# A change to a kernel

A Trainium2 kernel in raw Bass. Each change is traced through the code before it is run; then its result is given, and at the end why.

## The inputs

From the reference program:

~~~python
D_MODEL = 1024
BATCH = 1
SEQ = 512
DEPTH = 2
DEC_BATCH = 8
DEC_SEQ = 8
PAST_LEN = 1024
PAGE_SIZE = 128
N_A_LAYERS = DEPTH // 2
N_B_LAYERS = DEPTH - N_A_LAYERS
D_FF = 2816
CONV_WIDTH = 31
CONV_INNER = D_MODEL
GROUPS = ((128, 1), (512, 4), (2048, 16))
N_GROUPS = 3
HEADS_PER_GROUP = 8
HEAD_DIM = 64
ATTN_WIDTH = HEADS_PER_GROUP * HEAD_DIM
Q_WIDTH = N_GROUPS * ATTN_WIDTH
KV_WIDTH = N_GROUPS * 2 * ATTN_WIDTH
N_BUCKETS = 32
MAX_DISTANCE = 2048
QBLOCK = 128
EPS = 1e-6
NEG_INF = -1e30
kernel_name = "yoco_conformer_dilated_attn_step"
_drawn_inputs = setup_inputs
def setup_inputs(seed: int = 0) -> dict:
    key = jax.random.key(seed)
    ks = jax.random.split(key, 24)
    def nrm(k, shape, scale):
        return jax.random.normal(k, shape, jnp.float32) * scale
    def buf(w):
        return min(w, PAST_LEN)
    kvshape = (2, HEADS_PER_GROUP, HEAD_DIM)
    return {
        "x_prompt": nrm(ks[0], (BATCH, SEQ, D_MODEL), 1.0),
        "x_sample": nrm(ks[1], (DEC_BATCH, DEC_SEQ, D_MODEL), 1.0),
        "state_conv": nrm(ks[2], (N_A_LAYERS, DEC_BATCH, CONV_WIDTH - 1, CONV_INNER), 0.5),
        "cache_kv_w128": nrm(ks[3], (DEC_BATCH, buf(GROUPS[0][0])) + kvshape, 1.0),
        "cache_kv_w512": nrm(ks[4], (DEC_BATCH, buf(GROUPS[1][0])) + kvshape, 1.0),
        "cache_kv_w2048": nrm(ks[5], (DEC_BATCH, buf(GROUPS[2][0])) + kvshape, 1.0),
        "norms": 1.0 + nrm(ks[6], (DEPTH, 3, D_MODEL), 0.02),
        "ffn_w_in": nrm(ks[7], (DEPTH, 2, D_MODEL, 2 * D_FF), D_MODEL ** -0.5),
        "ffn_w_out": nrm(ks[8], (DEPTH, 2, D_FF, D_MODEL), D_FF ** -0.5),
        "conv_w_pw1": nrm(ks[9], (N_A_LAYERS, D_MODEL, 2 * CONV_INNER), D_MODEL ** -0.5),
        "conv_b_pw1": nrm(ks[10], (N_A_LAYERS, 2 * CONV_INNER), 0.02),
        "conv_w_dw": nrm(ks[11], (N_A_LAYERS, CONV_WIDTH, CONV_INNER), CONV_WIDTH ** -0.5),
        "conv_b_dw": nrm(ks[12], (N_A_LAYERS, CONV_INNER), 0.02),
        "conv_ln_g": 1.0 + nrm(ks[13], (N_A_LAYERS, CONV_INNER), 0.02),
        "conv_ln_b": nrm(ks[14], (N_A_LAYERS, CONV_INNER), 0.02),
        "conv_w_pw2": nrm(ks[15], (N_A_LAYERS, CONV_INNER, D_MODEL), CONV_INNER ** -0.5),
        "conv_b_pw2": nrm(ks[16], (N_A_LAYERS, D_MODEL), 0.02),
        "norm_kv": 1.0 + nrm(ks[17], (D_MODEL,), 0.02),
        "w_kv": nrm(ks[18], (D_MODEL, KV_WIDTH), D_MODEL ** -0.5),
        "attn_w_q": nrm(ks[19], (N_B_LAYERS, D_MODEL, Q_WIDTH), D_MODEL ** -0.5),
        "attn_w_o": nrm(ks[20], (N_B_LAYERS, ATTN_WIDTH, D_MODEL), ATTN_WIDTH ** -0.5),
        "rel_bias": nrm(ks[21], (N_BUCKETS, N_GROUPS * HEADS_PER_GROUP), 0.5),
        "norm_final": 1.0 + nrm(ks[22], (D_MODEL,), 0.02),
    }
def setup_inputs(seed=0):
    import zlib
    import numpy as np
    out = dict(_drawn_inputs(seed))
    spreads = {}
    factors = {'conv_ln_g': 4.029,
     'conv_ln_b': 4.637,
     'conv_b_pw2': 2.859,
     'norm_kv': 8.162,
     'norm_final': 8.045}
    for name, (base, spread) in spreads.items():
        noise = np.random.default_rng([zlib.crc32(name.encode()), seed]).standard_normal(out[name].shape)
        drawn = base * np.exp(spread * noise) if base else spread * noise
        out[name] = __import__('jax').numpy.asarray(drawn.astype(out[name].dtype))
    for name, factor in factors.items():
        out[name] = (out[name] * factor).astype(out[name].dtype)
    return out
~~~

## The kernel

This version passes the check below. Parts that the changes do not touch are left out, as marked.

~~~python
import concourse.bass as bass
from concourse import mybir
import numpy as np
f32, f32r = mybir.dt.float32, mybir.dt.float32r
ALU, ACT, AX = mybir.AluOpType, mybir.ActivationFunctionType, mybir.AxisListType
P = 128
D, FF, SEQ, NB, NT = 1024, 2816, 512, 8, 8
SMP = NB * NT
TOK = SEQ + SMP
HALF = TOK // 2
KD, KF = D // P, FF // P
CW = 31
CD = 3
CP = KD - CD
NQ, NS = 4, 8
# ... lines 16 to 26 left out
R_LEN = R0_LEN + 2 * R1_LEN
PW2_PAIR = (0, 2, 1, 2, 0, 1, 0, 1)
R_PIECE = ((0, 512), (512, 1024), (R_LEN - 510, R_LEN))
T0W = SEQ + 3
C1, C2, C0, CN = 0, 512, 1024, 1152
SC = CN + 3 * NT
# ... lines 33 to 36 left out
CB = {ph: sum(CHUNKS[x] for x in _W_PHASES[:n]) for n, ph in enumerate(_W_PHASES)}
# ... lines 38 to 40 left out
BLK = 4 * P
# ... lines 42 to 61 left out
    count, place = [0, 0, 0], {}
# ... lines 63 to 93 left out
    one = np.zeros((33, R_LEN), np.float32)
    def put(col, ok, dist):
        one[np.where(ok, bucket(np.where(ok, dist, 0)), 32), col] = 1.0
# ... lines 97 to 151 left out
    count, place = dict(act=0, dve=0), {}
    for q, (what, engine) in enumerate(order):
        count[engine] += 1
        place[what] = (q, engine, count[engine])
# ... lines 156 to 160 left out
        self.engine, self.sem, self.n, self.i, self.per = engine, sem, 0, None, 0
# ... lines 162 to 164 left out
    def wait(self, back=0):
        at = self.n - back
# ... lines 167 to 172 left out
def trunk_program(nc, I, O):
    sb0 = (nc.sbuf_usable_end - nc.sbuf_bytes_remaining + 63) // 64 * 64
    at = [sb0]
    def place(name, shape, dt=f32):
        t = nc.alloc_sbuf_tensor_at(name, shape, dt, offset=at[0])
        at[0] += (int(np.prod(shape[1:])) * 4 + 31) // 32 * 32
        return t
# ... lines 180 to 182 left out
    w_at = at[0]
# ... lines 184 to 195 left out
    at[0] = rstd_at
    hSa = place("hSa", [P, 4, P], f32r)
    at[0] = ta_at
    junk = place("junk", [P, D])
    at[0] = ta_at
    hSb = place("hSb", [P, 4, P], f32r)
    at[0] = keep
# ... lines 203 to 205 left out
    def region(*what):
        at[0] = A0
        got = [place(*w) for w in what]
        assert at[0] <= A_END, (what, at[0] - A0)
        return got
    A_END = nc.sbuf_usable_end
    at[0] = w_at
    wst = place("wst", [P, 4, 8 * P])
    at[0] = w_at + 10 * BLK * 4
    wHL = place("wHL", [P, 2, 2, 8 * P], f32r)
    wH, wL = wHL[:, :, 0, :], wHL[:, :, 1, :]
    at[0] = w_at + 4 * BLK * 4
    hlA = place("hlA", [P, 3, 2, BLK], f32r)
    at[0] = w_at + 4 * BLK * 4
    oWA = place("oWA", [P, 2 * NU * P], f32r)
    RAW = 10
    at[0] = w_at + RAW * BLK * 4
    raws = place("raws", [P, 3, 4 * BLK])
    hlS, cs = region(("hlS", [P, 4, 2, BLK], f32r), ("cs", [P, 6, HALF]))
    assert at[0] <= A0 + 12 * BLK * 4
    px = (cs[:, 0:2], cs[:, 2:4])
    sum_rows = cs[0:64, 4:6].rearrange("p a b -> p (a b)")[:, 0:TOK - 2 * P]
    at[0] = A0
    oWB = place("oWB", [P, 2 * NU * P], f32r)
    oW = (oWA, oWB)
    at[0] = A0 + 12 * BLK * 4
# ... lines 232 to 234 left out
    assert at[0] <= A_END
    at[0] = C0_ + (2 * NU - 2) * TOK * 4
    diag = place("diag", [P, TT, P])
    assert at[0] <= A_END
    at[0] = sb0 + KD * TOK * 4
    tM = place("tM", [P, 4, KD // 2, 2, HALF], f32r)
    assert at[0] <= w_at
    def terms(skip, many, some):
        at[0] = C0_ + skip
        got = place(f"hM{many}{skip}", [P, many, 4, HALF]), place(f"hW{some}{skip}", [P, some, 4, HALF])
        assert at[0] <= A_END
        return got
    at[0] = C0_
    xr, parR = place("xr", [P, TT, D]), place("parR", [NPAR, D])
    UE = 30 + SEQ + NB * (30 + NT)
    UW = UE + 2
    VW = UE - 2
    stR, ucat, cT, un, wR, wQ, id32 = region(
        ("stR", [120, 2, D]), ("ucat", [P, KD, UW]), ("cT", [P, KD, 2, HALF]),
        ("un", [P, KD, SMP]), ("wR", [P, NQ, KD, NS]), ("wQ", [P, 4, KD, NS]), ("id32", [P, 32]))
    c_at = A_END // 32 * 32 - 2 * KD * TOK * 4
    assert at[0] <= c_at
    at[0] = c_at
    cH, cL = place("cH", [P, KD, 2, HALF], f32r), place("cL", [P, KD, 2, HALF], f32r)
    at[0] = c_at
    uV, dW = place("uV", [P, 2, 4, VW]), place("dW", [P, 2, 4, NS, 32])
    assert at[0] <= c_at + 2 * KD * TOK * 4
    at[0] = A0
    cst = place("cst", [SMP, 2, D])
# ... lines 264 to 282 stand in the diff
        ("qc", [P, 12, 4, P]), ("qTs", [P, 12, SMP]), ("qs", [P, 12, 32]), ("vcA", [P, 9, AW]), ("vcB", [P, 9, AW]),
        ("kc", [P, 9, AW]), ("kin", [P, 12, P]), ("vinA", [P, 12, P]), ("bTA", [P, 2, T0W + 2 * P]))
    at[0] = A0 + (12 * 4 * P + 12 * SMP + 12 * 32 + 2 * 9 * AW) * 4
    oH, oL = place("oH", [P, PAIRS, 2, HALF], f32r), place("oL", [P, PAIRS, 2, HALF], f32r)
    after_o = at[0]
    TERMS = {0: terms((TT * D + D) * 4, 2, 2), 1: terms(0, 2, 1), 2: terms(2 * TT * AW * 4, 4, 2),
             3: terms(after_o - C0_, 2, 2)}
    H0 = sb0 + KD * TOK * 4
    PW = T0W + 2 * P
    at[0] = H0
    sPA, sPB, sS, pT, oT = (place("sPA", [P, 2, PW + 1]), place("sPB", [P, 2, PW + 1]), place("sS", [P, SC]),
# ... lines 294 to 296 left out
    assert at[0] <= w_at
    sbias, kTs, kT, vinB, bTB = (place("sbias", [P, SC]), place("kTs", [P, PAIRS, SC]), place("kT", [P, 2, 12, P]),
                                 place("vinB", [P, 12, P]), place("bTB", [P, 2, PW]))
    assert at[0] <= w_at + 22 * BLK * 4
    sP, vc, vin, bT = (sPA, sPB), (vcA, vcB), (vinA, vinB), (bTA, bTB)
    rstd4 = rstd[:].rearrange("p a b -> p (a b)")[:, 0:TOK // 4]
    us = ucat[:, :, 30 + SEQ:UE].rearrange("p k (b t) -> p k b t", b=NB)
# ... lines 304 to 306 left out
    at[0] = H0
    yg, yst = place("yg", [P, KD, 2, HALF]), place("yst", [P, TT, D])
    assert at[0] <= w_at + 4 * BLK * 4
    ps = nc.alloc_psum_tensor("ps", [P, 8, 512], f32)
# ... lines 311 to 326 left out
    sbd = nc.dram_tensor("sbd", (P, SC), f32, kind="Internal").ap()
    kvs = nc.dram_tensor("kvs", (TOK, 6 * AW), f32, kind="Internal").ap()
    kvs3 = kvs.rearrange("t (g x) -> (t g) x", g=3)
    names = """par_in norms_in gain_t gain_ready xa_copied xs_t x_in0 x_in1 bias_in st_in rvec_out sbd_out sbias_in kv_out0 kv_out1 kv_copy cache_copy
        state_copy conv_out y_out w_h w_ready pe_chunk wo_even evac x_ready h_h h_ready
        f_in0 f_in1 f_in2 sums f_h f_ready f_mm fo_mm t_x t_sum t_h t_ready p1_copied c11_out u34_out c22_out
# ... lines 333 to 339 stand in the diff
    S = {n: nc.alloc_semaphore(n) for n in names}
    w_in = [nc.alloc_semaphore(f"w_in{s}") for s in range(4)]
    HB, hn = {}, 0
    for name, k in (("pw1", 8), ("pw2", 8), ("kv", 8), ("q", 8), ("wo", 8)):
        HB[name] = hn
# ... lines 345 to 379 left out
    w_view["pw1"] = I["conv_w_pw1"][0].rearrange("(k p) n -> p k n", p=P)
    w_view["pw2"] = I["conv_w_pw2"][0].rearrange("(k p) n -> p k n", p=P)
    w_view["kv"] = I["w_kv"].rearrange("(k p) n -> p k n", p=P)
    w_view["q"] = I["attn_w_q"][0].rearrange("(k p) n -> p k n", p=P)
    w_view["wo"] = I["attn_w_o"][0].rearrange("(k p) n -> p k n", p=P)
    def chunk_source(sp, ph, i, s):
# ... lines 386 to 390 left out
        if ph in ("pw2", "q"):
# ... lines 392 to 396 left out
    def _(sp):
        xp = I["x_prompt"][0].rearrange("(k p) n -> p k n", p=P)
        xs = I["x_sample"].rearrange("b t n -> (b t) n")
# ... lines 400 to 405 left out
        def parameters():
            sp.dma_start(parR[NORM_KV:NORM_KV + 1, :], I["norm_kv"][None, :]).then_inc(S["par_in"], 16)
            sp.dma_start(parR[NORM_F:NORM_F + 1, :], I["norm_final"][None, :]).then_inc(S["par_in"], 16)
            sp.dma_start(parR[B_PW1:B_PW1 + 2, :], I["conv_b_pw1"].rearrange("a (b n) -> (a b) n", b=2)
                         ).then_inc(S["par_in"], 16)
            for row, name in ((B_DW, "conv_b_dw"), (LN_G, "conv_ln_g"), (LN_B, "conv_ln_b"), (B_PW2, "conv_b_pw2")):
                sp.dma_start(parR[row:row + 1, :], I[name]).then_inc(S["par_in"], 16)
            for a, b in ((W_DW, W_DW + 16), (W_DW + 16, NPAR)):
                sp.dma_start(parR[a:b, :], I["conv_w_dw"][0, a - W_DW:b - W_DW]).then_inc(S["par_in"], 16)
# ... lines 415 to 420 left out
        def load(n, g, j):
            slot, _ = LOAD[n, g, j]
            if j < NU:
                w = I["ffn_w_in"][n // 2, n % 2].rearrange("(k e p) n -> p e k n", p=P, e=2)
                raw, c = blk[:, RAW + 4 * slot:RAW + 4 * slot + 4], (NU * g + j) * P
                for up, rows in enumerate((raw[:, 0:3:2], raw[:, 3:0:-2])):
# ... lines 427 to 429 left out
            else:
                w = I["ffn_w_out"][n // 2, n % 2].rearrange("(k p) n -> p k n", p=P)
# ... lines 432 to 434 left out
        def loads(n):
            for t in range(SEGS * (NU + KD)):
                g, j = divmod(t, NU + KD)
                if t < 3:
                    if n:
                        sp.wait_ge(S["f_ready"], split_no(n - 1, 1, "out", KD - 1))
                        if t:
                            ph = ("", "pw2", "kv", "wo")[n]
                            sp.wait_ge(S["pe_chunk"], CB[ph] + CHUNKS[ph] - 2 + t)
# ... lines 444 to 461 left out
            else:
                with sp.Fori(start, n) as i:
                    for s in range(4):
                        chunk(ph, i, s)
        loads(0)
# ... lines 467 to 472 stand in the diff
            if n == 0:
                sp.wait_ge(S["st_ready"], KD)
            if n >= 2:
                sp.wait_ge(S["conv_mm"], n - 1)
            for g in range(2):
                for q in range(NQ):
                    sp.dma_start(uV[32 * q:32 * q + 32, n % 2, g, :], ucat[32 * g:32 * g + 32, ct, q:q + VW]
                                 ).then_inc(S[f"uv_in{n % 2}"], 16)
        def spread_taps():
            sp.wait_ge(S["wr_ready"], 1)
            for g in range(4):
                for q in range(NQ):
                    sp.dma_start(wQ[32 * q:32 * q + 32, g, :, :], wR[32 * g:32 * g + 32, q, :, :]
                                 ).then_inc(S["wq_in"], 16)
        done = CD
        for c in range(4, 24):
            if c < 16:
                chunk("pw1", c // 4, c % 4)
            elif c < 20:
                chunk("pw2", 0, c % 4)
            if c == 5:
                spread_taps()
            if c % 2 and c >= 7 and (c - 7) // 2 == done < KD:
                spread(done)
# ... lines 497 to 509 stand in the diff
        sp.dma_start(sbd, sbias0[:]).then_inc(S["sbd_out"], 16)
        loads(1)
        after_units(1, "kv")
        stream("kv", 1)
        loads(2)
# ... lines 515 to 531 left out
        def pair_bias(j):
            for h2 in range(2):
                for g, (off, step, col, n) in enumerate(((0, 4, 0, T0W), (R0_LEN, 1, T0W, P),
# ... lines 535 to 537 left out
        c512 = I["cache_kv_w512"].rearrange("b (k p) v h d -> b p k v (h d)", p=P)
        c128 = I["cache_kv_w128"].rearrange("b p v h d -> b p v (h d)")
        c2048 = I["cache_kv_w2048"].rearrange("b (k m t) v h d -> b k m t v (h d)", k=4, t=16)
        def fresh(dst, b, kv, sem):
            r0 = (SEQ + NT * b) * 3
            sp.dma_start(dst, kvs3[r0:r0 + 24, kv * AW:(kv + 1) * AW]).then_inc(sem, 16)
        def key_rows(b, x):
            if x == 0:
                sp.dma_start(kc[:, 0:4, :], c512[b, :, :, 0, :]).then_inc(S["kc_in0"], 16)
            elif x == 1:
                for k in range(4):
                    sp.dma_start(kc[:, 4 + k, :], c2048[b, k, :, 0:NT, 0, :]).then_inc(S["kc_in1"], 16)
# ... lines 550 to 552 left out
        def value_rows(b, x):
# ... lines 554 to 556 left out
            elif x == 1:
                for k in range(4):
                    sp.dma_start(vc[b % 2][:, 4 + k, :], c2048[b, k, :, 0:NT, 1, :]).then_inc(sem, 16)
# ... lines 560 to 564 left out
        for c in range(4, 12):
# ... lines 566 to 568 left out
            elif c < 8:
# ... lines 570 to 572 left out
            elif c < 11:
# ... lines 574 to 577 left out
        sp.wait_ge(S["pe_chunk"], CB["wo"])
        sp.wait_ge(S["evac"], MB["q"] + 12 + 4)
        sp.dma_start(sbias[:], sbd).then_inc(S["sbias_in"], 16)
        for s in range(-1, UNITS + 3):
# ... lines 582 to 590 left out
            elif s == 2:
# ... lines 592 to 623 left out
    def _(pool):
# ... lines 625 to 637 left out
        def shift_cache(g, entries=range(NB), ph=None, start=0, every=0):
            for at_, b in enumerate(entries):
                if ph in FFN:
                    pool.wait_ge(S["f_mm"], SEGS * len(PRODUCT[0]) * FFN[ph] + start + at_ * every)
                else:
                    pool.wait_ge(S["pe_chunk"], CB[ph] + start + at_ * every)
                n = CACHE[g] - NT
                src = I[f"cache_kv_w{WIN[g]}"][b, NT:CACHE[g]].rearrange("t v h d -> t (v h d)")
# ... lines 646 to 651 left out
        pool.dma_start(O["conv_sample"][0, :, 0:CW - 1 - NT], I["state_conv"][0, :, NT:]).then_inc(S["state_copy"], 16)
        def taps(n):
            if n >= 2:
                pool.wait_ge(S["conv_mm"], n - 1)
            nc.gpsimd.tensor_tensor(
                dW[:, n % 2], id32[:].rearrange("p (a b c) -> p a b c", a=1, b=1).broadcast_to([P, 4, NS, 32]),
# ... lines 658 to 675 stand in the diff
        me.wait()
        pool.wait_ge(S["bias_h"], 2)
        nc.gpsimd.tensor_tensor(relEl[:], relE[:], relEh[:].bitcast(f32), ALU.subtract).then_inc(S["rel_low"], 1)
        me.mark(nc.gpsimd.tensor_tensor(relql[:], relq[:], relqh[:].bitcast(f32), ALU.subtract))
        me.wait()
        for tg in range(2):
            for t4 in range(4):
                t = 4 * tg + t4
                q = slice(32 * t4, 32 * t4 + 32)
                for x, rel in enumerate((relqh, relql)):
                    dst = sel[q, x, tg, :, :].rearrange("p g (j x) -> p g j x", j=PAIRS)[:, :, :, t:t + NT + 1:NT]
                    src = rel[q, :].rearrange("p (g j x) -> p g j x", g=3, j=PAIRS)
# ... lines 688 to 693 stand in the diff
                pool.dma_start(O["conv_prompt"][0, 0], cst[0:30, 0, :]).then_inc(S["conv_out"], 16)
            pool.dma_start(O["conv_sample"][0, b, CW - 1 - NT:], cst[b * NT:(b + 1) * NT, 1, :]
                           ).then_inc(S["conv_out"], 16)
        squares("ffn1_in")
        shift_cache(2, range(4, 8), "ffn1", 14, 35)
        squares("kv")
        for n in range(6):
            pool.wait_ge(S["kv_evac"], 5 * n + 10)
# ... lines 702 to 704 left out
            pool.dma_start(kvs[SEQ:TOK, cols], kvst[0:SMP, n % 2, 4, :]).then_inc(out, 16)
        pool.wait_ge(S["kv_out0"], 16 * 6)
        pool.wait_ge(S["kv_out1"], 16 * 6)
        for g in range(3):
# ... lines 709 to 712 left out
            pool.dma_start(O[f"kv{g}_sample"][:, CACHE[g] - NT:].rearrange("b t v h d -> b t (v h d)"),
                           kvs[SEQ:TOK, cols].rearrange("(b t) n -> b t n", t=NT)).then_inc(S["kv_copy"], 16)
# ... lines 715 to 725 left out
    def _(act):
        me = Steps(act, S["act_self"])
        def split_high(c, s, size):
# ... lines 729 to 732 left out
            else:
                act.wait_ge(S["pe_chunk"], c - 1)
            act.wait_ge(w_in[s], (c - s) * 4 + 16)
            nc.scalar.copy(wH[:, s % 2, 0:size], wst[:, s, 0:size]).then_inc(S["w_h"], 1)
        def gain_high(ph, k):
            act.wait_ge(S["x_ready"], KD * XV[ph] + k + 1)
            g = column(k, GAIN[ph])
            if ph == "final":
                nc.scalar.mul(tokens(yg, k), tokens(xT, k), g).then_inc(S["yg_ready"], 1)
            else:
                nc.scalar.mul(tokens(hH, k), tokens(xT, k), g).then_inc(S["h_h"], 1)
# ... lines 744 to 763 left out
        def scales(n):
# ... lines 765 to 769 left out
            nc.scalar.mul(diag[0:SMP, 4, 0:SMP], ident[0:SMP, 0:SMP], rstdT[0:SMP, 4:5]).then_inc(S["diag_ready"], 1)
        def scales_out(n, sample):
            act.wait_ge(S["bc_mm"], 2 * n + sample + 1)
            if sample:
                nc.scalar.copy(tokens(rstd)[:, SEQ:TOK], ps[:, 4, 0:SMP]).then_inc(S["std_ready"], 1)
            else:
                nc.scalar.copy(tokens(rstd)[:, 0:SEQ], ps[:, 4, :]).then_inc(S["bc_out"], 1)
# ... lines 777 to 780 left out
        def term_high(n, p, k):
# ... lines 782 to 790 left out
            nc.scalar.mul(o, xT[:, 2 * p + k], column(2 * p + k, GAIN[ph])).then_inc(S["t_x"], 1)
        def term_split_high(n, p, x):
            act.wait_ge(S["t_sum"], 3 * (KD // 2) * n + 3 * p + x)
            o, a = term_parts(n, p, x, 0)
            nc.scalar.copy(o, a).then_inc(S["t_h"], 1)
        def unit_high(n, g, what, u):
# ... lines 797 to 808 left out
            nc.scalar.copy(o, a).then_inc(S["f_h"], 1)
        def out_high(n, g, m):
# ... lines 811 to 821 left out
            nc.scalar.copy(o, a).then_inc(S["f_h"], 1)
# ... lines 823 to 827 left out
        def units(n, g):
# ... lines 829 to 831 left out
            def act_high(u):
# ... lines 833 to 836 left out
                nc.scalar.copy(actH[:, u], tb[:]).then_inc(S["act_h"], 1)
            for u in range(NU):
# ... lines 839 to 850 left out
                nc.scalar.copy(cs[:, 0], ps[:, P_BANK["P1"], 0:HALF]).then_inc(S["p1_copied"], 1)
# ... lines 852 to 893 left out
        act.dma_start(parR[NORM:NORM + 6, :], I["norms"].rearrange("a b n -> (a b) n")).then_inc(S["norms_in"], 16)
# ... lines 895 to 908 left out
        def x_tile(k):
            act.wait_ge(S["x_t"], k + 1)
            nc.scalar.copy(tokens(xT, k)[:, 0:SEQ], ps[:, X_BANK[k], :]).then_inc(S["xa_copied"], 1)
# ... lines 912 to 938 left out
        def conv_out(n):
            act.wait_ge(S["conv_mm"], n + 1)
            o, b = tokens(cT, CD + n), par[:, CD + n:CD + n + 1, B_DW]
            nc.scalar.activation(o[:, 0:SEQ], ps[:, 0, :], ACT.Identity, bias=b)
            nc.scalar.activation(o[:, SEQ:TOK], ps[:, 1, 0:SMP], ACT.Identity, bias=b).then_inc(S["cp_ready"], 1)
        for ct in range(KD):
            for v in range(2):
                c = CB["pw1"] + 2 * ct + v + 2
                if CB["pw1"] + 2 < c < CB["pw1"] + 16:
                    split_high(c, c % 4, SIZE["pw1"])
            if 2 <= ct <= CD:
                t = ct - 1
                act.wait_ge(S["u_ready"], ct)
                nc.scalar.activation(tokens(cT, t)[:, 0:SEQ], ucat[:, t, 0:SEQ], ACT.Identity, scale=column(t, W_DW),
                                     bias=column(t, B_DW))
                nc.scalar.activation(tokens(cT, t)[:, SEQ:TOK].rearrange("p (b t) -> p b t", b=NB),
                                     us[:, t, :, 0:NT], ACT.Identity, scale=column(t, W_DW),
# ... lines 956 to 962 stand in the diff
                for c in range(CB["pw2"], CB["pw2"] + 2):
                    split_high(c, c % 4, NEXT_SIZE["pw1"])
            if ct > CD:
                conv_out(ct - 1 - CD)
        for n in range(4):
            rows = 30 if n < 2 else SMP
# ... lines 969 to 985 stand in the diff
                act.wait_ge(S["var_mm"], k - 1)
            nc.scalar.activation((ta, tb)[k % 2][:], cT[:, k], ACT.Square).then_inc(S["csq_ready"], 1)
# ... lines 988 to 997 stand in the diff
            act.wait_ge(S["ln_in"], k + 1)
            me.mark(nc.scalar.activation(cT[:, k], cT[:, k], ACT.Silu, scale=par[:, k:k + 1, LN_G],
                                         bias=par[:, k:k + 1, LN_B]))
            me.wait()
            nc.scalar.copy(cH[:, k], cT[:, k]).then_inc(S["h_h"], 1)
        for m in range(KD):
            c = CB["pw2"] + m + 2
            split_high(c, c % 4, SIZE["pw2"] if m < KD - 2 else NEXT_SIZE["pw2"])
# ... lines 1006 to 1010 left out
            if m == 2:
                act.wait_ge(S["b_mm"], 3)
                nc.scalar.mul(sbias0[:, C1:C2], ps[:, 7, :], -1.0).then_inc(S["b_ev"], 1)
                nc.scalar.mul(sbias0[:, C0:CN], ps[:, 6, 0:P], -1.0)
                for g in range(3):
                    a = P + 3 * NT * g
                    nx = nc.scalar.mul(sbias0[:, CN + g:SC:3], ps[:, 6, a + g:a + 3 * NT:3], -1.0)
                nx.then_inc(S["b_ev"], 1)
            if m == KD - 3:
# ... lines 1020 to 1023 left out
                act.wait_ge(S["w_ready"], CB["pw2"] + CHUNKS["pw2"])
# ... lines 1025 to 1028 left out
        for x in range(2):
            for src, c in ((hH, 0), (hL, SMP)):
                nx = nc.scalar.copy(hS[x][:, :, c:c + SMP], src[:, 4 * x:4 * x + 4, 1, HALF - SMP:HALF].bitcast(f32))
            nx.then_inc(S["hs_ready"], 1)
        for n in range(6):
            for s in range(4):
# ... lines 1035 to 1040 left out
                if s == 3:
                    act.wait_ge(S["pe_chunk"], CB["kv"] + 4 * n + 4)
                    act.wait_ge(S["kv_evac"], 5 * n + 5)
                    if n >= 2:
                        act.wait_ge(S[f"kv_out{n % 2}"], 32 * (n // 2))
                    nc.scalar.mul(kvst[0:SMP, n % 2, 4, :], ps[SMP:P, 4, :], rstdT[SMP:P, 4:5]).then_inc(S["kv_low"], 1)
# ... lines 1047 to 1051 left out
        act.wait_ge(S["pe_chunk"], CB["kv"] + CHUNKS["kv"])
# ... lines 1053 to 1058 left out
        def keys_prompt(j, g):
            q, _, _ = TURN["kp", j, g]
            act.wait_ge(S["t_mm"], q + 1)
            nc.scalar.copy(kT[:, j % 2, 4 * g:4 * g + 4, :].rearrange("p x n -> p (x n)"), turned(("kp", j, g))
                           ).then_inc(S["t_act"], 1)
        def keys_sample(e, x, j):
# ... lines 1065 to 1067 left out
            nc.scalar.copy(kTs[:, j, a:a + n], turned(("ks", e, x, j))[:, 0:n]).then_inc(S["t_act"], 1)
# ... lines 1069 to 1099 left out
        for k in range(PAIRS):
            nc.scalar.copy(oH[:, k, 0], oT[:, k, 0]).then_inc(S["h_h"], 1)
        act.wait_ge(S["t_dve"], TURN["o", NB - 1][2])
        act.wait_ge(S["o_evac"], UNITS)
        for k in range(PAIRS):
            nc.scalar.copy(oH[:, k, 1], oT[:, k, 1]).then_inc(S["h_h"], 1)
# ... lines 1106 to 1129 left out
        nc.scalar.copy(sum_rows, ps[0:64, 4, 0:TOK - 2 * P]).then_inc(S["row_out"], 1)
# ... lines 1131 to 1140 left out
    def _(dve):
# ... lines 1142 to 1162 left out
        def residual(ph, m, chunk, p, scale):
            if ph == "wo" and m % 2 == 0:
                dve.wait_ge(S["wo_even"], m // 2 + 1)
            else:
                dve.wait_ge(S["pe_chunk"], chunk + 1)
# ... lines 1168 to 1396 left out
        def prepare():
# ... lines 1398 to 1403 left out
            nc.vector.reduce_sum(id32[:], ident[:].rearrange("p (q i) -> p i q", q=NQ), AX.X).then_inc(S["wr_ready"], 1)
        def state(half):
            for k in range(4 * half, 4 * half + 4):
                dve.wait_ge(S["st_t"], k // 2 + 1)
                c = k % 2 * 240
                nc.vector.tensor_copy(us[:, k, :, 0:30],
                                      ps[:, k % 4 // 2, c:c + 240].rearrange("p (b t) -> p b t", b=NB)
                                      ).then_inc(S["st_ready"], 1)
        done = [0]
        def taps(n):
            for x in range(done[0], min(done[0] + n, CD * CW)):
                ct, k = divmod(x, CW)
                c, w = tokens(cT, ct), column(ct, W_DW + k)
                u, v = ucat[:, ct, k:k + SEQ], us[:, ct, :, k:k + NT]
                cs = c[:, SEQ:TOK].rearrange("p (b t) -> p b t", b=NB)
                if k == 0 and ct:
                    continue
                if k == 1 and ct:
                    dve.wait_ge(S["tap_first"], ct)
                if k == 0:
                    dve.wait_ge(S["u_ready"], ct + 1)
                    dve.wait_ge(S["st_ready"], KD)
                    nc.vector.tensor_scalar(c[:, 0:SEQ], u, w, column(ct, B_DW), ALU.mult, ALU.add)
                    nx = nc.vector.tensor_scalar(cs, v, w, column(ct, B_DW), ALU.mult, ALU.add)
                else:
                    me.wait()
                    nc.vector.scalar_tensor_tensor(c[:, 0:SEQ], u, w, c[:, 0:SEQ], ALU.mult, ALU.add)
                    nx = nc.vector.scalar_tensor_tensor(cs, v, w, cs, ALU.mult, ALU.add)
                if k < CW - 1:
                    me.mark(nx)
                else:
                    nx.then_inc(S["c_ready"], 1)
            done[0] += n
        for ct in range(KD):
            for v in range(2):
# ... lines 1439 to 1441 left out
                dve.wait_ge(S["pe_chunk"], c + 1)
                if ct and v == 0:
                    dve.wait_ge(S["u_ready"], ct)
# ... lines 1445 to 1451 left out
            dve.wait_ge(S["evac"], MB["pw1"] + 2 * ct + 6)
            dve.wait_ge(S["glu_done"], ct + 1)
            a, g, w = tokens(ta), tokens(tb), column(ct, B_PW1)
            nc.vector.scalar_tensor_tensor(ucat[:, ct, 30:30 + SEQ], a[:, 0:SEQ], w, g[:, 0:SEQ], ALU.add, ALU.mult)
            nc.vector.scalar_tensor_tensor(
                us[:, ct, :, 30:30 + NT], a[:, SEQ:TOK].rearrange("p (b t) -> p b t", b=NB), w,
                g[:, SEQ:TOK].rearrange("p (b t) -> p b t", b=NB), ALU.add, ALU.mult).then_inc(S["u_ready"], 1)
# ... lines 1459 to 1462 left out
        dve.wait_ge(S["mu_mm"], KD)
        for k in range(KD):
            nc.vector.scalar_tensor_tensor(cT[:, k], pair(1), -1.0 / D, cT[:, k], ALU.mult, ALU.add
                                           ).then_inc(S["cc_ready"], 1)
        split_low(CB["pw2"] + 1, (CB["pw2"] + 1) % 4, NEXT_SIZE["pw1"])
        dve.wait_ge(S["lnstd_ready"], 1)
        nc.vector.reciprocal(rstd4, rstd4).then_inc(S["lninv_ready"], 1)
        dve.wait_ge(S["cc_ready"], KD)
        dve.wait_ge(S["ln_bc"], 1)
        for k in range(KD):
            nc.vector.tensor_tensor(cT[:, k], cT[:, k], pair(1), ALU.mult).then_inc(S["ln_in"], 1)
# ... lines 1474 to 1489 left out
        for n in range(6):
            for s in range(4):
                c = 4 * n + s + 2
                if n == 0 and s == 2:
                    dve.wait_ge(S["stdT_ready"], 1)
                    nc.vector.reciprocal(rstdT[:, 0:TT], rstdT[:, 0:TT]).then_inc(S["kv_evac"], 5)
                    dve.wait_ge(S["kv_evac"], 5)
                if n == 5 and s == 2:
                    units_start(2, 0)
                if s == 3:
                    if n >= 2:
                        dve.wait_ge(S[f"kv_out{n % 2}"], 32 * (n // 2))
                    for t in range(4):
                        dve.wait_ge(S["kv_mm"], 4 * n + t + 1)
                        nc.vector.tensor_scalar(kvst[:, n % 2, t, :], ps[:, t, :], rstdT[:, t:t + 1], None, ALU.mult
                                                ).then_inc(S["kv_evac"], 1)
                    dve.wait_ge(S["kv_low"], n + 1)
                    nc.vector.scalar_tensor_tensor(kvst[0:SMP, n % 2, 4, :], ps[0:SMP, 4, :], rstdT[0:SMP, 4:5],
                                                   kvst[0:SMP, n % 2, 4, :], ALU.mult, ALU.add).then_inc(S["kv_evac"], 1)
# ... lines 1509 to 1522 left out
        for c in range(12):
            split_low(CB["q"] + c + 2, (c + 2) % 4, SIZE["q"] if c < 10 else None)
            dve.wait_ge(S["pe_chunk"], CB["q"] + c + 1)
# ... lines 1526 to 1654 left out
    def _(pe):
# ... lines 1656 to 1673 left out
        def in_phase(ph):
            n, cb, mb = CHUNKS[ph] // 4, CB[ph], MB[ph]
            def body(i, first):
                if first:
                    pe.wait_ge(S["px_ready"], out_no(2, 1, KD - 2))
                for s in range(4):
# ... lines 1680 to 1688 left out
                    nx.then_inc(S["pe_chunk"], 1)
# ... lines 1690 to 1737 left out
        def first_unit(n):
# ... lines 1739 to 1745 left out
            if n == 2:
                for what in ("P1", "P6", "P5"):
                    if what == "P5":
                        pe.wait_ge(S["kv_evac"], 32)
                    for p in range(4):
                        part(what, p)
                pe.wait_ge(S["kv_evac"], 35)
# ... lines 1753 to 1882 left out
        def state_tiles(half):
            if half == 0:
                pe.wait_ge(S["st_in"], 16)
            else:
                pe.wait_ge(S["st_ready"], 4)
# ... lines 1888 to 1894 left out
        def convolve(n):
            s = n % 2
            pe.wait_ge(S["taps_ready"], n + 1)
            pe.wait_ge(S[f"uv_in{s}"], 16 * 8 * (n // 2 + 1))
            pe.wait_ge(S[f"uv_gp{s}"], 16 * 8 * (n // 2 + 1))
            if n:
                pe.wait_ge(S["cp_ready"], n)
            else:
                pe.wait_ge(S["st_ready"], KD)
            for k in range(NS):
                for g in range(4):
                    nc.tensor.matmul(ps[32 * g:32 * g + 32, 0, :], dW[:, s, g, k, :], uV[:, s, g, 4 * k:4 * k + SEQ],
                                     start=k == 0, stop=k == NS - 1, tile_position=(0, 32 * g))
            for k in range(NS):
                for g in range(4):
                    x = uV[:, s, g, 30 + SEQ:30 + SEQ + NB * (30 + NT) - 2]
                    x = bass.AP(x.tensor, x.offset + 4 * k, [list(x.ap[0]), [30 + NT, NB], [1, NT]])
# ... lines 1912 to 1916 left out
        def mean_of(k):
            if k < CD:
                pe.wait_ge(S["c_ready"], k + 1)
            else:
                pe.wait_ge(S["cp_ready"], k - CD + 1)
            for t in range(2):
                nx = nc.tensor.matmul(ps[:, 2 + t, 0:HALF], ones[:], cT[:, k, t, :], start=summed[0] == 0,
                                      stop=summed[0] == KD - 1)
            nx.then_inc(S["mu_mm"], 1)
            summed[0] += 1
        for c in range(16):
# ... lines 1928 to 1936 left out
            nx.then_inc(S["pe_chunk"], 1)
# ... lines 1938 to 1942 left out
            if c % 2 and (c - 3) // 2 >= CD:
                convolve((c - 3) // 2 - CD)
                if (c - 3) // 2 > CD:
                    if (c - 3) // 2 == CD + 1:
                        pe.wait_ge(S["std_ready"], ROUND["pw1"])
                    mean_of((c - 3) // 2 - 1)
        pe.wait_ge(S["evac"], MB["pw1"] + 16 + 4)
        pe.wait_ge(S["un_ready"], 1)
        for n in range(4):
            for k in range(4):
                kk = n % 2 * 4 + k
                if n < 2:
                    nx = nc.tensor.transpose(ps[0:30, 4 + n, k * P:(k + 1) * P], ucat[:, kk, SEQ:SEQ + 30], ident[:])
# ... lines 1956 to 1958 left out
        mean_of(KD - 2)
        for k in range(CD - 1):
            mean_of(k)
        convolve(CP - 1)
        def prompt_bias(n):
# ... lines 1964 to 1986 stand in the diff
                a = q * (TOK // 4)
                nx = nc.tensor.matmul(ps[32 * q:32 * q + 32, 0, 0:TOK // 4], ones[:, 0:32],
# ... lines 1989 to 2004 stand in the diff
        def pw2_part(m, k):
            nx = split_mm(halves(PW2_PAIR[m]), wH[:, m % 2, k * P:(k + 1) * P], wL[:, m % 2, k * P:(k + 1) * P],
                          cH[:, k], cL[:, k], k == 0, k == KD - 1)
            if k == KD - 1:
                nx.then_inc(S["pe_chunk"], 1)
        pe.wait_ge(S["b_ev"], 4)
        for k in range(KD + 3):
            if k < KD:
                if k == 0:
                    pe.wait_ge(S["w_ready"], CB["pw2"] + 1)
                pe.wait_ge(S["h_ready"], HB["pw2"] + k + 1)
                pw2_part(0, k)
            if k >= 3:
                if k == 3:
                    pe.wait_ge(S["w_ready"], CB["pw2"] + 2)
                pw2_part(1, k - 3)
        for m in range(2, KD):
            pe.wait_ge(S["w_ready"], CB["pw2"] + m + 1)
            pe.wait_ge(S["x_ready"], KD * XV["ffn1_in"] + m - 1)
            if m == 2:
                pe.wait_ge(S["ln_in"], KD)
# ... lines 2026 to 2030 left out
        def kv_columns(n, first):
            for s in range(4):
# ... lines 2033 to 2035 left out
                for t in range(TT):
                    if s == 0 and not first:
                        pe.wait_ge(S["kv_evac"], n * 5 + (t + 1))
                    if t == 4 and first and s % 2 == 0:
                        pe.wait_ge(S["hs_ready"], s // 2 + 1)
                    for k2 in range(2):
                        k = 2 * s + k2
                        a, b = wH[:, s % 2, k2 * AW:(k2 + 1) * AW], wL[:, s % 2, k2 * AW:(k2 + 1) * AW]
                        if t < 4:
# ... lines 2045 to 2048 left out
                            if k == KD - 1:
                                nx.then_inc(S["kv_mm"], 1)
# ... lines 2051 to 2054 left out
                nx.then_inc(S["pe_chunk"], 1)
# ... lines 2056 to 2201 left out
        for m in range(KD):
# ... lines 2203 to 2208 left out
            wo_half(m, 1).then_inc(S["wo_even" if m % 2 == 0 else "pe_chunk"], 1)
# ... lines 2210 to 2253 left out
~~~

## The check

Each version is built for the chip and then run in the instruction-level simulator with its race detector on. The run must end, and the outputs must be finite and agree with the reference within bounds. A version can fail by a data race, a semaphore race, a deadlock, NaN or inf, wrong values, a read of memory that it has not written, or a refusal by the build. The simulator fills memory that was never written with NaN and refuses most reads of bytes that still belong to an earlier tile.

## Change 1, to the kernel above

~~~diff
--- before.py
+++ after.py
@@ -264,19 +264,24 @@
     at[0] = A0 + 2 * D * 4
     Rsb, sbias0 = place("Rsb", [24, R_LEN]), place("sbias0", [P, SC])
     at[0] = sb0 + KD * TOK * 4
-    relE, relq = place("relE", [33, 24]), place("relq", [P, 24])
     e_at = [at[0]]
     E1 = place("E1", [33, R_LEN])
     e_at.append(at[0])
     E2 = place("E2", [P, 2, SC])
     e_at.append(at[0])
-    Ebad, sel, selm = place("Ebad", [NT, SC]), place("sel", [P, 2, 2, 3, P], f32r), place("selm", [NT, P])
+    Ebad = place("Ebad", [NT, SC])
     E1r, E2r, Ebadr = (nc.alloc_sbuf_tensor_at(n, list(t.shape), f32r, offset=o) for n, t, o in (
         ("E1r", E1, e_at[0]), ("E2r", E2, e_at[1]), ("Ebadr", Ebad, e_at[2])))
+    assert at[0] <= sb0 + 3 * KD * TOK * 4
+    at[0] = w_at + 8 * BLK * 4
+    relE, relq, selm = place("relE", [33, 24]), place("relq", [P, 24]), place("selm", [NT, P])
     relEh, relEl, relqh, relql, selmh = (place("relEh", [33, 24], f32r), place("relEl", [33, 24], f32r),
                                          place("relqh", [P, 24], f32r), place("relql", [P, 24], f32r),
                                          place("selmh", [NT, P], f32r))
-    assert at[0] <= sb0 + 3 * KD * TOK * 4
+    assert at[0] <= w_at + 10 * BLK * 4
+    at[0] = w_at + 18 * BLK * 4
+    sel = place("sel", [P, 2, 2, 3, P], f32r)
+    assert at[0] <= w_at + 22 * BLK * 4
     at[0] = C0_
     kvst = place("kvst", [P, 2, TT, AW])
     qc, qTs, qs, vcA, vcB, kc, kin, vinA, bTA = region(
@@ -333,7 +338,7 @@
         c12_out silu_in px_ready
         sq_in sq_added sq_ready ss_done std_ready ssT_done stdT_ready silu_done act_in act_h act_ready kv_low hs_ready row_out root_done inv_done diag_ready bc_mm bc_out ident_ready
         consts_ready par_t par_ready x_t b_mm b_ev sel_ready glu_done st_t st_ready u_ready u_t u_ev
-        c_ready mu_mm cc_ready csq_ready var_mm rel_void rel_in rel_low tap_first bias_h lninv_ready ln_bc lnstd_ready ln_in kv_mm kv_evac wr_ready wq_in taps_ready uv_in0 uv_in1 uv_gp0 uv_gp1
+        c_ready mu_mm cc_ready csq_ready var_mm rel_void rel_in rel_low hot_in tap_first bias_h lninv_ready ln_bc lnstd_ready ln_in kv_mm kv_evac wr_ready wq_in taps_ready uv_in0 uv_in1 uv_gp0 uv_gp1
         conv_mm cp_ready un_ready q_ready k_in v_in0 v_in1
         b_in0 b_in1 t_mm t_act t_dve s_mm sm_ready p_ready dn_ready pn_ready pv_mm o_evac kc_in0 kc_in1 kc_in2
         vc_in0 vc_in1 yg_ready yt y_low y_high y_inv dve_self act_self pool_self""".split()
@@ -467,6 +472,10 @@
         after_units(0, "pw1")
         sp.wait_ge(S["fo_mm"], out_no(0, 1, KD - 1))
         sp.dma_start(stR[:], I["state_conv"][0].rearrange("(h b) t n -> (b t) h n", h=2)).then_inc(S["st_in"], 16)
+        sp.dma_start(relE[0:32, :], I["rel_bias"]).then_inc(S["rel_in"], 16)
+        for q in range(4):
+            sp.dma_start(relq[32 * q:32 * q + 32, :], I["rel_bias"]).then_inc(S["rel_in"], 16)
+        sp.dma_start(selm[:], I["unseen_rows"]).then_inc(S["rel_in"], 16)
         def spread(ct):
             n = ct - CD
             sp.wait_ge(S["u_ready"], ct + 1)
@@ -497,13 +506,9 @@
                 done += 1
         sp.wait_ge(S["pe_chunk"], CB["pw2"])
         sp.wait_ge(S["uv_in0"], 16 * 8 * 3)
-        sp.dma_start(relE[0:32, :], I["rel_bias"]).then_inc(S["rel_in"], 16)
-        sp.dma_start(E1[:], I["onehot"]).then_inc(S["rel_in"], 16)
-        for q in range(4):
-            sp.dma_start(relq[32 * q:32 * q + 32, :], I["rel_bias"]).then_inc(S["rel_in"], 16)
+        sp.dma_start(E1[:], I["onehot"]).then_inc(S["hot_in"], 16)
         sp.dma_start(E2[:], I["onehot_sample"].rearrange("h p c -> p h c")).then_inc(S["bias_in"], 16)
         sp.dma_start(Ebad[:], I["unseen_sample"]).then_inc(S["bias_in"], 16)
-        sp.dma_start(selm[:], I["unseen_rows"]).then_inc(S["bias_in"], 16)
         stream("pw2", 1)
         sp.wait_ge(S["b_ev"], 6)
         sp.dma_start(rvec, Rsb[:]).then_inc(S["rvec_out"], 16)
@@ -658,18 +663,6 @@
                 wQ[:, :, CD + n, :].rearrange("p a (b c) -> p a b c", c=1).broadcast_to([P, 4, NS, 32]),
                 ALU.mult).then_inc(S["taps_ready"], 1)
         pool.wait_ge(S["wr_ready"], 1)
-        pool.wait_ge(S["wq_in"], 16 * 16)
-        for n in range(CP):
-            taps(n)
-            pool.wait_ge(S["u_ready"], CD + n + 1)
-            if n == 0:
-                pool.wait_ge(S["st_ready"], KD)
-            for g in range(2, 4):
-                for q in range(NQ):
-                    pool.dma_start(uV[32 * q:32 * q + 32, n % 2, g, :],
-                                   ucat[32 * g:32 * g + 32, CD + n, q:q + VW]).then_inc(S[f"uv_gp{n % 2}"], 16)
-        pool.wait_ge(S["pe_chunk"], CB["pw2"])
-        pool.wait_ge(S["taps_ready"], CP)
         nc.gpsimd.memset(relE[32:33, :], NEG).then_inc(S["rel_void"], 1)
         pool.wait_ge(S["rel_void"], 1)
         me.mark(nc.gpsimd.memset(sel[:].bitcast(f32), 0.0))
@@ -688,6 +681,17 @@
                     nx = nc.gpsimd.tensor_copy(dst.rearrange("p g j x -> p (g j) x"),
                                                src.rearrange("p g j x -> p (g j) x").bitcast(f32))
         nx.then_inc(S["sel_ready"], 1)
+        pool.wait_ge(S["sel_ready"], 1)
+        pool.wait_ge(S["wq_in"], 16 * 16)
+        for n in range(CP):
+            taps(n)
+            pool.wait_ge(S["u_ready"], CD + n + 1)
+            if n == 0:
+                pool.wait_ge(S["st_ready"], KD)
+            for g in range(2, 4):
+                for q in range(NQ):
+                    pool.dma_start(uV[32 * q:32 * q + 32, n % 2, g, :],
+                                   ucat[32 * g:32 * g + 32, CD + n, q:q + VW]).then_inc(S[f"uv_gp{n % 2}"], 16)
         for b in range(NB):
             if b == 0:
                 pool.wait_ge(S["u_ev"], 4)
@@ -956,7 +960,13 @@
                                      bias=column(t, B_DW)).then_inc(S["tap_first"], 1)
             act.wait_ge(S["evac"], MB["pw1"] + 2 * ct + 6)
             nc.scalar.activation(tb[:], tb[:], ACT.Sigmoid, bias=column(ct, B_PW1 + 1)).then_inc(S["glu_done"], 1)
-            if ct == KD - 1:
+            if ct == 0:
+                act.wait_ge(S["rel_in"], 16 * 6)
+                act.wait_ge(S["rel_void"], 1)
+                nc.scalar.copy(relEh[:], relE[:]).then_inc(S["bias_h"], 1)
+                nc.scalar.copy(relqh[:], relq[:]).then_inc(S["bias_h"], 1)
+                nc.scalar.copy(selmh[:], selm[:]).then_inc(S["bias_h"], 1)
+            elif ct == KD - 1:
                 act.wait_ge(S["u_ready"], KD)
                 nc.scalar.copy(un[:].rearrange("p k (b t) -> p k b t", b=NB), us[:, :, :, 30:30 + NT]
                                ).then_inc(S["un_ready"], 1)
@@ -969,17 +979,18 @@
             act.wait_ge(S["u_t"], n + 1)
             nc.scalar.copy(cst[0:rows, n // 2, n % 2 * 512:(n % 2 + 1) * 512], ps[0:rows, 4 + n, :]
                            ).then_inc(S["u_ev"], 1)
-        act.wait_ge(S["rel_in"], 16 * 6)
-        act.wait_ge(S["rel_void"], 1)
-        nc.scalar.copy(relEh[:], relE[:]).then_inc(S["bias_h"], 1)
-        nc.scalar.copy(relqh[:], relq[:]).then_inc(S["bias_h"], 1)
+        act.wait_ge(S["hot_in"], 16)
         nc.scalar.copy(E1r[:], E1[:]).then_inc(S["bias_h"], 1)
+        act.wait_ge(S["bias_in"], 16 * 2)
+        nc.scalar.copy(E2r[:].rearrange("p a b -> p (a b)"), E2[:].rearrange("p a b -> p (a b)")).then_inc(S["bias_h"], 1)
         conv_out(CP - 1)
-        act.wait_ge(S["bias_in"], 16 * 3)
-        nc.scalar.copy(selmh[:], selm[:]).then_inc(S["bias_h"], 1)
-        nc.scalar.copy(E2r[:].rearrange("p a b -> p (a b)"), E2[:].rearrange("p a b -> p (a b)")).then_inc(S["bias_h"], 1)
         nc.scalar.copy(Ebadr[:], Ebad[:]).then_inc(S["bias_h"], 1)
         root_table()
+        act.wait_ge(S["c_ready"], CD)
+        act.wait_ge(S["b_mm"], 1)
+        for n, (a, b) in enumerate(R_PIECE):
+            c = n * 512
+            nc.scalar.mul(Rsb[:, c:b], ps[0:24, 4 + n, c - a:b - a], -1.0).then_inc(S["b_ev"], 1)
         for k in range(KD):
             act.wait_ge(S["cc_ready"], k + 1)
             if k >= 2:
@@ -988,10 +999,6 @@
         act.wait_ge(S["var_mm"], KD)
         nc.scalar.activation(rstd4, ps[:, 0, 0:TOK // 4], ACT.Sqrt, scale=1.0 / D, bias=eps[:, 0:1]
                              ).then_inc(S["lnstd_ready"], 1)
-        act.wait_ge(S["b_mm"], 1)
-        for n, (a, b) in enumerate(R_PIECE):
-            c = n * 512
-            nc.scalar.mul(Rsb[:, c:b], ps[0:24, 4 + n, c - a:b - a], -1.0).then_inc(S["b_ev"], 1)
         act.wait_ge(S["b_mm"], 2)
         nc.scalar.mul(sbias0[:, C2:C0], ps[:, 1, :], -1.0).then_inc(S["b_ev"], 1)
         for k in range(KD):
@@ -1964,23 +1971,26 @@
             a, b = R_PIECE[n]
             nc.tensor.matmul(ps[0:24, 4 + n, 0:b - a], relEh[:], E1r[:, a:b], start=True, stop=False)
             return nc.tensor.matmul(ps[0:24, 4 + n, 0:b - a], relEl[:], E1r[:, a:b], start=False, stop=True)
-        pe.wait_ge(S["u_ev"], 4)
-        pe.wait_ge(S["bias_h"], 3)
-        pe.wait_ge(S["rel_low"], 1)
-        for n in range(3):
-            nx = prompt_bias(n)
-        nx.then_inc(S["b_mm"], 1)
-        mean_of(CD - 1)
-        mean_of(KD - 1)
         def sample_bias(out, a, b, g):
             for tg in range(2):
                 for x in range(2):
                     nc.tensor.matmul(out, sel[:, x, tg, g, :], E2r[:, tg, a:b],
                                      start=tg == 0 and x == 0, stop=False)
+            if a == C1:
+                pe.wait_ge(S["bias_h"], 6)
             return nc.tensor.matmul(out, selmh[:], Ebadr[:, a:b], start=False, stop=True)
+        pe.wait_ge(S["u_ev"], 4)
+        pe.wait_ge(S["bias_h"], 4)
+        pe.wait_ge(S["rel_low"], 1)
+        for n in range(3):
+            nx = prompt_bias(n)
+        nx.then_inc(S["b_mm"], 1)
+        mean_of(KD - 1)
+        pe.wait_ge(S["bias_h"], 5)
         pe.wait_ge(S["sel_ready"], 1)
-        pe.wait_ge(S["bias_h"], 6)
         sample_bias(ps[:, 7, :], C1, C2, 1)
+        sample_bias(ps[:, 1, :], C2, C0, 2).then_inc(S["b_mm"], 1)
+        mean_of(CD - 1)
         for k in range(KD):
             pe.wait_ge(S["csq_ready"], k + 1)
             for q in range(4):
@@ -1989,16 +1999,16 @@
                                       tokens((ta, tb)[k % 2])[:, a:a + TOK // 4], start=k == 0, stop=k == KD - 1,
                                       tile_position=(0, 32 * q))
             nx.then_inc(S["var_mm"], 1)
-        sample_bias(ps[:, 1, :], C2, C0, 2).then_inc(S["b_mm"], 1)
+        pe.wait_ge(S["b_ev"], 3)
+        sample_bias(ps[:, 6, 0:P], C0, CN, 0)
+        sample_bias(ps[:, 6, P:P + 3 * NT], CN, SC, 0)
         pe.wait_ge(S["lninv_ready"], 1)
         for q in range(4):
             a = q % 2 * (TOK // 4)
             nx = nc.tensor.matmul(ps[:, 2 + q // 2, a:a + TOK // 4],
                                   ident[:, 32 * q:32 * q + 1].broadcast_to([P, P]), rstd4, start=True, stop=True)
         nx.then_inc(S["ln_bc"], 1)
-        pe.wait_ge(S["b_ev"], 3)
-        sample_bias(ps[:, 6, 0:P], C0, CN, 0)
-        for g in range(3):
+        for g in range(1, 3):
             a = P + 3 * NT * g
             nx = sample_bias(ps[:, 6, a:a + 3 * NT], CN, SC, g)
         nx.then_inc(S["b_mm"], 1)
~~~

### Trace

1. The hunks, in diff order.
 - Placement: `relE, relq, selm` and the split copies move to `w_at + 8 * BLK * 4`, and `sel` moves to `w_at + 18 * BLK * 4`. E1, E2 and Ebad start at H0.
 - Names: `hot_in` is added.
 - SP: relE, four relq rows and selm load after stR on `rel_in`. E1 alone uses `hot_in`, and E2 and Ebad use `bias_in`.
 - Pool: the sel building moves ahead of the taps and uV copies. Waits on pe_chunk CB["pw2"] and on taps_ready CP go.
 - ACT: relEh, relqh and selmh are made at ct 0. E1r and E2r come before conv_out(4), Ebadr after it. The Rsb copies move before the squares, with a new c_ready wait.
 - PE: `mean_of(KD-1)`, sample bias in banks 7 and 1, `mean_of(CD-1)`, variance, two bank 6 pieces, ln_bc, and the rest of bank 6.

2. Space. wst is 4*1024 floats = 8 BLK, so 0..8. wHL is 4096 floats at 10..18. The gaps are 8..10 (4096 B) and 18..22 (8192 B). The small tiles take 96+96+512+4*96+512 = 1600 B. sel takes 2*2*3*128*4 = 6144 B. Both asserts hold, and neither gap meets the streamed weights.

3. Do the gaps still belong to FFN 0? hlA covers 4..10, oWA starts at 4, and the third raw slot covers 18..22. The SP loads of relE, relq and selm follow `sp.wait_ge(S["fo_mm"], out_no(0, 1, KD - 1))`, the last product of FFN 0, so PE has finished with hlA and oWA. Pool's memsets follow `pool.wait_ge(S["wr_ready"], 1)`, raised by DVE in `prepare`. The call site of `prepare` is left out. It is defined in the conv section, after the FFN text in DVE's stream. No printed line puts it before the last FFN 0 residual.

4. Are they overwritten too early? loads(1) writes raw slots on SP after `sp.wait_ge(S["b_ev"], 6)`. b_ev counts 3 (Rsb), 1 (C2), 1 (C1) and 1 (`nx`, last), total 6. The last two follow `act.wait_ge(S["b_mm"], 3)`, hence every read of sel, selmh and relEh. The next use of hlA needs those loads. This is closed.

5. Counts. rel_in: 1 + 4 + 1 = 6 DMAs, and ACT waits for 96, the full sum. hot_in: one DMA, wait 16. bias_in: E2 and Ebad, wait 32. No wait stands at a partial sum that another DMA could fill. bias_h: relEh 1, relqh 2, selmh 3, E1r 4, E2r 5, Ebadr 6, all from ACT in order. Pool waits for 2 and reads relEh and relqh. PE waits for 4 before E1r, 5 before E2r, and 6 inside `sample_bias` when `a == C1`. C1 is 0 and that is the first call, so later calls are covered too.

6. Is there a cycle at ct 0? ACT raises glu_done for ct 0, then waits for rel_in and rel_void. rel_void needs Pool, and Pool needs wr_ready from DVE. If DVE called `prepare` only after work needing an ACT split issued later than ct 0, both would stall. The lines that place the call (1445-1451) are left out. SP's `spread_taps` at c 5 already needs wr_ready early, but does not settle which ct. The printed lines show no cycle, and this remains the residual risk. Pool's own wait for bias_h 2 comes after it has issued rel_void, so Pool and ACT do not block each other.

7. Pool order. relE row 32 is memset while DMA fills rows 0..31, so the bytes are disjoint. ACT reads all 33 rows after both signals. The sel memset is followed by `me.wait()`, and relql is marked and waited for before the copies. The removed pe_chunk wait protected the H0 region, which sel has left. The taps_ready wait guarded nothing that now follows. `taps(n)` and the uV copies keep their conv_mm, u_ready and st_ready waits. Pool's sel work needs nothing from `convolve`.

8. E tiles at H0. SP still waits for `pe_chunk` CB["pw2"] and uv_in0 16*8*3, which is n = 0, 2, 4. The pw1 operands there are no longer being read. ACT now waits for E2 and Ebad before conv_out(4). Their DMAs need only SP, whose last spread (n = 4) waits for conv_mm 4-1 = 3. convolve(4) needs cp_ready 4, given by conv_out(3) inside the ct 7 trip. No ring forms.

9. Does the earlier Rsb write hit ucat? Rsb starts at A0+8192, exactly where ucat starts after stR (2*1024*4). One ucat column tile is 848*4 = 3392 B. Rsb is at most about 6.1 KB, over tiles 0 and 1. DVE reads tiles 0..2 in its taps until c_ready 3. The new `act.wait_ge(S["c_ready"], CD)` closes this. PE's transposes of ucat ended before u_t 4, which ACT waited for. The ACT readers of tiles 0 and 1 end with the `un` copy, whose un_ready PE waits for before it raises u_t, and ACT waited for u_t 4.

10. sbias0 lies over tiles 1 to 4 at most. Tiles from 3 on are read by the SP and Pool spreads. Those landed before convolve(4), and ACT waited for conv_mm 5 in conv_out(4). Its first write also stays after var_mm.

11. Does waiting for c_ready stall ACT? DVE taps need tap_first (given at ct 2 and 3), u_ready and st_ready. The first two pw2 high splits were issued at ct 7. Nothing DVE visibly needs for the third tile comes after this point on ACT.

12. PSUM. Prompt bias uses banks 4..6 after u_ev 4. Bank 7 is freed by the same wait. Bank 1 was read last by conv_out(4). `mean_of(KD-1)` waits for cp_ready 7-3+1 = 5, raised by that second activation, so bank 1 is free when sample bias starts. ACT reads it after b_mm 2, and PE writes it again only after `pe.wait_ge(S["b_ev"], 4)`. Variance is in bank 0, a separate bank.

13. Bank 6. PE writes it after b_ev 3, when ACT has read all three prompt pieces. The pieces 0:P, then 152-128 = 24 columns for g 0, then g 1 and g 2, are disjoint finished groups. Each `start` clears bits, not data, so earlier sums survive, as the Trainium skill's PSUM page says. b_mm becomes 3 only after g 2.

14. Means. Before this stretch the sums are k = 3..6, then 0, 1. Now 7 and 2 follow, eight in all, and `stop` falls on `mean_of(2)`. Only the order of an fp32 sum changes. mean_of(2) waits for c_ready 3, and PE reaches it after bias_h 6, which ACT issues before its c_ready wait. b_mm 1 is raised before that too.

15. Weighing. The riskiest new access is the early Rsb write over ucat, closed by the c_ready wait. Next come the early uses of the weight gaps, closed by fo_mm in front and b_ev 6 behind. The placement of `prepare` is unseen and could give a race or a stall, but no printed line shows either. The forecast is a pass.

Verdict before the run: it passes the check (chance of passing: 80 in 100).

### Result

The version passed the check. It also gave the right result on a Trainium2 chip.

## Why change 1 passed

A near version failed with a data race:

~~~text
RaceCondition: Serialization hazard (Pool instruction with Q7 core 0 reading SBUF partitions 32-47 then Pool instruction with Q7 core 2 reading SBUF partitions 32-47): the earlier instruction is Pool instruction #43 and engine Pool is only synchronized with Pool instructions through #31 when the current instruction issues; two Q7 cores both reading, or both writing, the same 16 SBUF partitions at the same time can corrupt data and hang the Pool engine (seen on trn2 hardware). Make the Pool engine wait for the earlier instruction's completion before it issues the current one.
Earlier instruction:
[cut]
~~~

From that version to this one:

~~~diff
--- before.py
+++ after.py
@@ -682,4 +682,5 @@
                                                src.rearrange("p g j x -> p (g j) x").bitcast(f32))
         nx.then_inc(S["sel_ready"], 1)
+        pool.wait_ge(S["sel_ready"], 1)
         pool.wait_ge(S["wq_in"], 16 * 16)
         for n in range(CP):
~~~

The change puts Pool's `sel` copies directly ahead of the tap multiplies. The copies work on 32-partition blocks, `q = slice(32 * t4, 32 * t4 + 32)`. At t4 = 1 the operand starts at partition 32, so core 0 reads 32-47. In `taps(n)` the inputs, `id32[:]` and `wQ[:, :, CD + n, :]`, take all partitions from 0, so core 2 reads 32-47.

The two meet on one block of partitions, and program order on Pool does not hold the cores together. The line that does is `pool.wait_ge(S["sel_ready"], 1)`, on the signal of the last copy.

The near version lacks only that line. Its message gives core 0, then core 2, reading partitions 32-47, with Pool synchronized through #31 while the earlier instruction is #43. The pair is likely a t4 = 1 copy and the first multiply; the message as printed names neither. `pool.wait_ge(S["wq_in"], 16 * 16)` counts DMAs and orders no Pool instruction.

Before the change the order was reversed, and `pool.wait_ge(S["taps_ready"], CP)` parted the multiplies from the `sel` work. The change removes it and adds its counterpart. The rule comes from the message; the GPSIMD page supports it by saying that consecutive Pool instructions are no barrier between cores.

The trace in hindsight. The forecast was right. But no step decided the point on which the near version broke: the new wait on `sel_ready` in Pool's stream is never quoted or tested. Step 7 examines that stretch and says "The taps_ready wait guarded nothing that now follows". This leaves out that the wait had parted multiplies and `sel` work, which still adjoin in reverse order. The closing choice, the early Rsb write behind `c_ready`, is a real risk, rightly closed. Recounted: 1600 and 6144 bytes, six `rel_in` DMAs, `b_ev` 6, 3392 bytes per ucat tile, eight means.

Steps 3 and 6 rested on the unprinted call of `prepare`; the pass settles that doubt for the simulator, and the chip run gave the right result.

To carry over. When Pool work is reordered, compare the start partitions of neighbouring Pool instructions: if a block such as 32-63 is followed by a full-width operand, look for a wait on the earlier instruction's completion, and give each removed Pool self-wait its counterpart in the new order.
